# A two-layer gated attention transformer with product-key expert lookup

A Trainium2 kernel in Tile, and a series of changes to it. Each change is traced through the code, then its result is given.

`Net` emits one instruction stream from Python generators, which `weave` and `beside` interleave by estimated cost, for two layers and two groups of 256 tokens (g = 0 the latents, g = 1 the context). Weights arrive through five `raw` slots and are mostly split into a float32r high and low part, so that TensorE accumulates three products in PSUM; ScalarE and VectorE copy out, normalise and apply the modulation columns kept in `mods`. The context of layer 0 fetches its expert rows by indirect DMA on GpSimd, while the latents run through all 128 expert blocks with gates that `gbuild` makes from one-hot matmuls. Every on-chip buffer is a tagged slot in a pool, and the framework derives the semaphores from the reads and writes of each tile.

## The inputs

The reference program's inputs, by name, type and shape:

~~~text
x: float32 [1, 256, 1024]
c: float32 [1, 1024]
ctx: float32 [1, 256, 1024]
c_ctx: float32 [1024]
w_mod: float32 [2, 1024, 6144]
b_mod: float32 [2, 6144]
g_attn: float32 [2, 1024]
g_ffn: float32 [2, 1024]
w_in: float32 [2, 1024, 5280]
g_cq: float32 [2, 384]
g_ckv: float32 [2, 256]
w_uq: float32 [2, 384, 768]
w_ukv: float32 [2, 256, 1024]
g_qn: float32 [2, 64]
g_kn: float32 [2, 64]
sink: float32 [2, 8]
w_oa: float32 [2, 512, 1024]
w_ob: float32 [2, 512, 1024]
w_ow: float32 [2, 512, 1024]
w_o: float32 [2, 1024, 1024]
w_pq: float32 [2, 1024, 2048]
sub_keys: float32 [2, 8, 2, 128, 128]
peer_u: float32 [2, 16384, 1024]
peer_v: float32 [2, 16384, 1024]
g_final: float32 [1024]
~~~

## The kernel

This version passes the check below. Parts that the changes do not touch are left out, as marked.

~~~python
import numpy as np
import concourse.bass as bass
import concourse.tile as tile
from concourse import bacc, mybir
from concourse.bass_utils import run_bass_kernel_spmd
F32 = mybir.dt.float32
F32R = mybir.dt.float32r
BF16 = mybir.dt.bfloat16
F16 = mybir.dt.float16
U32 = mybir.dt.uint32
AF = mybir.ActivationFunctionType
OP = mybir.AluOpType
AX = mybir.AxisListType
PSUM = bass.MemoryType.PSUM
P = 128
T = 256
NTB = 2
D = 1024
KC = 8
L = 2
RAW, WHI = 5, 4
H = 8
EPS = 1e-6
NEG = -1e30
NKEY = 128
TOPK = 16
SW = (32, 32, 32, 32)
GR = 32
GSCALE = 32768.0
DIRECT = ((0, 0),)
K0, K1, K2 = 0.1, 0.5, 0.06
R0, R1, R2, R3 = 0.6, 0.30, 0.42, 0.9
PACKG = (1,)
UPS = (0.5, 0.45)
EARLY = True
PACKED = (("g_attn", KC), ("g_ffn", KC), ("g_cq", 3), ("g_ckv", 2), ("b_mod", 48), ("g_qn", 64), ("g_kn", 64), ("sink", 8))
PACK = [("cc", 2 * KC), ("ident", P), ("rope", 96 * NTB), ("g_final", KC)]
PACK += [(f"{nm}{l}", w) for l in range(L) for nm, w in PACKED]
ROWS = ((0, 1, 16, 0), (1, 2, 8, 16), (3, 2, 4, 32), (5, 3, 2, 40), (8, 8, 1, 46))
NCAND = 54
CHUNKS = (512, 416, 512, 512, 256)
class Dummy:
    def __getattr__(self, n):
        return self
    def __call__(self, *a, **k):
        return self
    def __getitem__(self, i):
        return self
    def __setitem__(self, i, v):
        pass
    def __iter__(self):
        return iter((self,) * 8)
class XView:
    def __init__(self, tiles):
        self.tiles = tiles
    def __call__(self, k):
        return self.tiles[k // 4][:, (k % 4) * T:(k % 4 + 1) * T]
class Engine:
    def __init__(self, net, real, key, base, rate):
        self.net, self.real, self.key, self.base, self.rate = net, real, key, base, rate
    def __getattr__(self, op):
        f = getattr(self.real, op)
        def run(*a, **k):
            o = a[0] if a else k["out"]
            n = 1
            for v in o.shape[1:]:
                n *= v
            if op in ("tensor_reduce", "max", "max_index"):
                n = 1
                for v in a[2 if op == "max_index" else 1].shape[1:]:
                    n *= v
            rate = self.rate
            if self.key == "V" and (op == "tensor_copy" or o.dtype == F16):
                rate *= 0.5
            if op == "indirect_dma_start":
                self.net.spend(self.key, 1.04)
                self.net.spend("D", 1.46)
            else:
                self.net.spend(self.key, self.base + rate * n)
            return f(*a, **k)
        return run
class Net:
    @classmethod
    def counter(cls):
        n = cls.__new__(cls)
        dm = Dummy()
        for a in ("tc", "nc", "d", "V", "S", "G", "PE", "cp", "wp", "big", "wk", "sm", "mm", "acc", "gains", "mods", "xd", "h2", "h32",
                  "ident", "iot4", "iot16", "ones", "mhalf", "rope", "mask", "silu", "htok", "g_final", "ga", "gbs", "h1", "ht", "pre"):
            setattr(n, a, dm)
        n.kvc = dm
        n.tk = (dm,) * 4
        n.tail = (((dm,) * 2,) * 2, dm)
        n.slot = {0: dm, 1: (dm, dm)}
        n.mx = {0: (dm,) * 7, 1: (dm,) * 7}
        n.uid = n.held = 0
        n.later = []
        n.early = None
        n.cnt = n
        return n
    def weave(self, *streams):
        act = []
        for s in streams:
            fn, a, b = s if isinstance(s, tuple) else (s, 0.0, 1.0)
            tot = sum(fn(self.cnt)) or 1.0
            act.append([a, a, (b - a) / tot, fn(self)])
        while act:
            e = min(act, key=lambda e: e[0])
            c = next(e[3], None)
            if c is None:
                act.remove(e)
                continue
            e[0] += c * e[2]
            yield c
    def beside(self, lead, gen, rate):
        due = 0.0
        for c in lead:
            yield c
            due += c * rate
            while due > 0.0:
                c2 = next(gen, None)
                if c2 is None:
                    due = -1e9
                else:
                    due -= c2
    def rest(self, n, gen, *fs):
        if n is not n.cnt:
            self.go(gen)
        yield 1.0
        for f in fs:
            yield from f(n)
    def paced(self, s, fn):
        def run(n):
            for c in fn(n):
                yield c * s
        return run
    def go(self, gen):
        for _ in gen:
            pass
    def __init__(self, tc, d, ctx):
# ... lines 140 to 152 left out
        self.G = Engine(self, nc.gpsimd, "G", 0.1, 0.0023)
        self.PE = nc.tensor
        pool = lambda name, **k: ctx.enter_context(tc.tile_pool(name=name, bufs=1, **k))
        self.cp = pool("cp")
# ... lines 157 to 160 left out
        self.mm = pool("mm", space=PSUM)
        self.acc = pool("acc", space=PSUM)
        self.later = []
        self.held = 0
        self.early = None
        self.uid = 0
    def nm(self, s):
        self.uid += 1
        return f"{s}_{self.uid}"
    def const(self, name, shape, dt=F32, src=None):
        t = self.cp.tile(shape, dt, tag=name, name=name)
        if src is not None:
            self.nc.sync.dma_start(t, src)
        return t
    def defer(self, fn):
        self.later.append(fn)
        self.held = 0
    def flush(self):
        fs, self.later = self.later, []
        for fn in fs:
            fn()
    def psum(self, acc=False):
        self.held += 1
        if self.held > 2:
            self.flush()
        if acc:
            return self.acc.tile([P, 512], F32, tag="acc", bufs=4, name=self.nm("acc"))
        return self.mm.tile([P, 512], F32, tag="mm", bufs=4, name=self.nm("mm"))
    BUFS = dict(t4=2, t2=1, p=2, pT=2, on=1, t1=3, sq=2, mt=2, oh=1, B=1, sk=2)
    def work(self, tag, shape, dt=F32):
        return self.wk.tile(shape, dt, tag=tag, name=self.nm(tag), bufs=self.BUFS[tag])
    def small(self, tag, shape, dt=F32):
        return self.sm.tile(shape, dt, tag=tag, name=self.nm(tag), bufs=2)
    SLACK = 4.0
    def spend(self, key, us):
        self.clk[key] = max(self.clk[key], max(self.clk.values()) - self.SLACK) + us
    def pick(self, **cost):
        now = max(self.clk.values()) - self.SLACK
        return min(cost, key=lambda e: max(self.clk[e], now) + cost[e])
    def copy(self, out, in_):
        if self is self.cnt or self.pick(S=0.6, V=0.62) == "S":
            self.S.activation(out, in_, AF.Copy)
        else:
            self.V.tensor_copy(out, in_)
    def load(self, src, n):
        t = self.wp.tile([P, 1024], F32, tag="raw", bufs=RAW, name=self.nm("raw"))
        self.nc.sync.dma_start(t[:, :n], src)
        if self is not self.cnt:
            self.spend("D", 0.00142 * n)
        return t
    def wsplit(self, src, widths=(512, 512)):
        w = self.load(src, sum(widths))
        out = []
        o = 0
        for n in widths:
            hi = self.wp.tile([P, 512], F32R, tag="whi", bufs=WHI, name=self.nm("whi"))
            lo = self.wp.tile([P, 512], F32R, tag="wlo", bufs=WHI, name=self.nm("wlo"))
            s = w[:, o:o + n]
            if self is self.cnt:
                out.append((hi, lo))
                continue
            if self.pick(S=0.2 + 0.00083 * n, V=0.4 + 0.00052 * n) == "S":
                self.S.activation(hi[:, :n], s, AF.Copy)
            else:
                self.V.tensor_copy(hi[:, :n], s)
            e = self.V if self.pick(V=0.07 + 0.00104 * n, G=0.1 + 0.0023 * n) == "V" else self.G
            e.tensor_tensor(lo[:, :n], s, hi[:, :n].bitcast(F32), OP.subtract)
            out.append((hi, lo))
            o += n
        self.flush()
        return out
    def mm3(self, out, lh, ll, rh, rl, start, stop):
        m = self.PE.matmul
        if self is not self.cnt:
            self.spend("P", 3 * max(rh.shape[-1], 256) / 2400)
        m(out, lh, rh, start=start, stop=False)
        m(out, lh, rl, start=False, stop=False)
        m(out, ll, rh, start=False, stop=stop)
    def mmw(self, out, w, rh, rl, nk):
        for k in range(nk):
            hi, lo = w[k // 4]
            ks = slice((k % 4) * P, (k % 4 + 1) * P)
            self.mm3(out, hi[:, ks], lo[:, ks], rh[:, k, :], rl[:, k, :], k == 0, k == nk - 1)
    def mmd(self, out, src, r, nk):
        w = self.load(src, nk * P)
        self.flush()
        if self is not self.cnt:
            self.spend("P", nk * 0.43)
        for k in range(nk):
            self.PE.matmul(out, w[:, k * P:(k + 1) * P], r[:, k, :], start=k == 0, stop=k == nk - 1)
    def hmm(self, out, src, g, direct=True):
        h = self.h2[g]
        if direct and self.h32.get(g) is not None:
            self.mmd(out, src, self.h32[g], KC)
        else:
            self.mmw(out, self.wsplit(src), h[:, 0], h[:, 1], KC)
    def rpow(self, ssq, n, dim):
        v = self.small("rp_v", [P, 8])
        r = self.small("rp_r", [P, 8])
        parts = ssq if isinstance(ssq, list) else [ssq]
        w = n // len(parts)
        for i, q in enumerate(parts):
            self.V.tensor_scalar(v[:, i * w:(i + 1) * w], q, 1.0 / dim, EPS, OP.mult, OP.add)
        self.G.tensor_tensor(r[:, :n], v[:, :n], self.mhalf[:, :n], OP.pow)
        return r
    def setup(self):
        d = self.d
        self.xd = {}
        for l in range(L + 1):
            for g in range(2):
                for st in range(2):
                    if l == 0 and st == 0:
                        self.xd[0, 0, g] = d["xT" if g == 0 else "cT"]
                    else:
                        self.xd[l, st, g] = self.tc.dram_tile([2, P, 4 * T], F32, name=f"xd{l}{st}{g}")
        self.htok = self.tc.dram_tile([P, D], F32, name="htok")
        pk = self.const("pk", [P, sum(w for _, w in PACK)], src=d["pk"])
        o = 0
        f = {}
# ... lines 280 to 282 left out
        self.gains = [{nm: f[f"{nm}{l}"] for nm, _ in PACKED} for l in range(L)]
        self.ident, self.g_final = f["ident"], f["g_final"]
        self.rope = f["rope"].rearrange("p (b e) -> p b e", b=NTB)
        cc = f["cc"]
        th = self.const("cth", [P, KC * 2])
        self.S.activation(th, cc, AF.Tanh, scale=0.5)
        self.V.scalar_tensor_tensor(th, th, 1.0, cc, OP.add, OP.mult)
        self.V.tensor_scalar(th, th, 0.5, None, OP.mult)
        self.silu = th.rearrange("p (n g) -> p n g", g=2)
        self.ones = self.const("ones", [P, P])
        self.V.memset(self.ones, 1.0)
        self.mhalf = self.const("mhalf", [P, 8])
        self.V.memset(self.mhalf, -0.5)
        self.mods = [self.const(f"mod{l}", [P, 48, 2]) for l in range(L)]
    def setup_more(self):
        d = self.d
        self.iot4 = self.const("iot4", [P, P, 4], F16)
        self.iot16 = self.const("iot16", [P, TOPK, TOPK], F16)
        io = self.work("t1", [P, P])
        self.nc.sync.dma_start(io, d["iota"])
        self.V.tensor_copy(self.iot4, io.unsqueeze(2).to_broadcast([P, P, 4]))
        self.V.tensor_copy(self.iot16, io[:, 0:TOPK].unsqueeze(1).to_broadcast([P, TOPK, TOPK]))
        self.mask = self.const("mask", [P, NTB, P], BF16)
        mk = self.work("t1", [P, NTB, P])
        self.nc.sync.dma_start(mk, d["mask"])
        self.V.tensor_copy(self.mask, mk)
        for l in range(L):
            c = self.gains[l]
            c["nsink"] = self.const(f"nsink{l}", [P, 8])
            self.V.tensor_scalar(c["nsink"], c["sink"], -1.0, None, OP.mult)
        yield 1.0
    def mod(self, l, lo, hi):
        m = self.mods[l]
        def turn(y, f):
            pt = self.psum()
            for j in range(4):
                self.PE.transpose(pt[:, j * 2:j * 2 + 2], y[0:2, j * P:(j + 1) * P], self.ident[0:2, 0:2])
            self.V.tensor_tensor(m[:, f:f + 4, :], pt[:, 0:8].rearrange("p (f g) -> p f g", g=2),
                                 self.gains[l]["b_mod"][:, f:f + 4].unsqueeze(2).to_broadcast([P, 4, 2]), OP.add)
        late = None
        for part in range(lo, hi):
            for n in range(2):
                ps = self.psum()
                for c in range(4):
                    w = self.load(self.d["w_mod"][self.MODS.index((l, part)), n, c], D)
                    self.flush()
                    for k2 in range(2):
                        k = c * 2 + k2
                        self.PE.matmul(ps[0:2, :], self.silu[:, k, :], w[:, k2 * 512:(k2 + 1) * 512], start=k == 0, stop=k == KC - 1)
                    if c == 1 and late:
                        turn(*late)
                        late = None
                    yield 1.5
                y = self.work("B", [P, 512])
                self.S.activation(y[0:2, :], ps[0:2, :], AF.Copy)
                late = (y, part * 8 + n * 4)
        turn(*late)
        yield 1.0
    MODS = [(0, p) for p in range(6)] + [(1, 0), (1, 1)]
    def mod_rows(self, l, lo, hi, gs=(0, 1)):
        m, V = self.mods[l], self.V
        cb = {}
        if len(gs) > 1:
            junk = self.big.tile([P, D], F32, tag="tk", name=self.nm("junk"))
        for g in gs:
            c = cb[g] = self.wk.tile([P, D], F32, tag=("ht", "gacc")[g], name=self.nm("cb"))
            self.nc.sync.dma_start(c, self.d["cv"][g].partition_broadcast(P))
            th = self.wp.tile([P, D], F32, tag="raw", bufs=RAW, name=self.nm("th"))
            self.S.activation(th, c, AF.Tanh, scale=0.5)
            V.scalar_tensor_tensor(c, th, 1.0, c, OP.add, OP.mult)
        for f in range(lo * 8, hi * 8):
            w = self.load(self.d["w_modT"][l, f], D)
            for g in gs:
                o = w
                if g != gs[-1]:
                    o = junk
                V.scalar_tensor_tensor(o, w, 0.5, cb[g], OP.mult, OP.mult, accum_out=m[:, f, g:g + 1])
            if f % 8 == 7:
                fs = slice(f - 7, f + 1)
                V.tensor_tensor(m[:, fs, gs[0]:gs[-1] + 1], m[:, fs, gs[0]:gs[-1] + 1],
                                self.gains[l]["b_mod"][:, fs].unsqueeze(2).to_broadcast([P, 8, len(gs)]), OP.add)
            yield 1.0
    def load_x(self, xd):
        t = []
        for i in range(2):
            w = self.work("t4", [P, 1024])
            self.nc.sync.dma_start(w, xd[i])
            t.append(w)
        return XView(t)
    def sumsq(self, ps, xk, k):
        sq = self.work("sq", [P, T])
        self.S.activation(sq, xk, AF.Square)
        for tb in range(NTB):
            self.PE.matmul(ps[tb][:, 0:1], sq[:, tb * P:(tb + 1) * P], self.ones[:, 0:1], start=k == 0, stop=k == KC - 1)
    def norm_r(self, x, ps=None):
        if ps is None:
            ps = [self.psum() for _ in range(NTB)]
            for k in range(KC):
                self.sumsq(ps, x(k), k)
        return self.norm_row(self.norm_inv(ps))
    def norm_inv(self, ps):
        return self.rpow([p[:, 0:1] for p in ps], 2, D)
    def norm_row(self, r, acc=False):
        rb = self.psum(acc)
        for tb in range(NTB):
            dg = self.work("t1", [P, P])
            self.V.tensor_scalar(dg, self.ident, r[:, tb:tb + 1], None, OP.mult)
            self.PE.matmul(rb[:, tb * P:(tb + 1) * P], self.ones, dg, start=True, stop=True)
        return rb
    def norm_mod(self, l, g, gname, ish, x=None, ps=None, htok=None, split=True, rb=None, h32=None):
# ... lines 393 to 399 left out
        h = self.big.tile([P, 2, KC, T], F32R, tag="h", bufs=2, name=self.nm("h")) if split else None
# ... lines 401 to 414 left out
        return h
    def proj(self, l, ch, h, lump=False):
        n = CHUNKS[ch]
        ps = [self.psum(not lump) for _ in range(NTB)]
# ... lines 419 to 445 left out
    def head_norm(self, ps, nh, gt, dst):
        jk = self.work("t2", [P, 512])
        self.S.activation(jk[:, :nh * 64], ps, AF.Square)
        ssq = self.small("hss", [P, 8])
        self.V.tensor_reduce(ssq[:, :nh], jk[:, :nh * 64].rearrange("p (h e) -> p h e", e=64), AX.X, OP.add)
        r = self.rpow(ssq[:, :nh], nh, 64)
        p3 = ps.rearrange("p (h e) -> p h e", e=64)
        self.V.tensor_tensor(dst, p3, r[:, :nh].unsqueeze(2).to_broadcast([P, nh, 64]), OP.mult)
        self.V.tensor_tensor(dst, dst, gt.unsqueeze(1).to_broadcast([P, nh, 64]), OP.mult)
    def rope_to(self, src, dst, tb, nh, half, off):
# ... lines 456 to 461 left out
        V = self.V
# ... lines 463 to 468 left out
    def heads_T(self, src, nb, dst, tb, scale=None):
        pt = self.psum()
        for j in range(nb):
            self.PE.transpose(pt[:, j * P:(j + 1) * P], src[:, j * P:(j + 1) * P], self.ident)
        o = dst[:, :, tb * P:(tb + 1) * P]
        i = pt[:, :nb * P].rearrange("p (j t) -> p j t", t=P)
        if scale is None:
            self.copy(o, i)
        else:
            self.S.activation(o, i, AF.Copy, scale=scale)
    def stats(self, l, g):
# ... lines 480 to 491 left out
        self.pre = (x, rb)
    def norm1(self, l, g, pre=False):
        x, rb = self.pre if pre else (None, None)
        self.h1[g] = self.norm_mod(l, g, "g_attn", 0, x, rb=rb)
        yield 1.0
    def project(self, l, g, kv_only=False, pre=False):
# ... lines 498 to 501 left out
        if not kv_only:
            f1 = self.big.tile([P, 8192], F32, tag="gbuf", bufs=2, name=self.nm("qkv"))
        if lat:
            kvt = f1[:, 4096:8192]
        else:
            kvt = self.big.tile([P, 4096], F32, tag="kvc", name=self.nm("kvc"))
# ... lines 508 to 514 left out
        if kv_only:
            ckT = self.wk.tile([P, 2, 2, T], F32R, tag="gacc", name=self.nm("ckT"))
        else:
            f2 = self.big.tile([P, 8192], F32R, tag="gbuf", bufs=2, name=self.nm("otm"))
# ... lines 519 to 522 left out
        krs = self.wk.tile([P, NTB, 32], F32, tag="krs", bufs=2, name=self.nm("krs"))
# ... lines 524 to 598 left out
    def attend(self, l, g, pre=False):
# ... lines 600 to 606 left out
        def both(f1, f2):
            def run(n):
                yield from f1(n)
                yield from f2(n)
            return run
# ... lines 612 to 621 left out
        xt = self.big.tile([P, 2, 4 * T], F32, tag="tk", name=self.nm("xt"))
# ... lines 623 to 639 left out
        if not lat:
            htok = [self.wk.tile([P, D], F32, tag=t, name=self.nm(t)) for t in ("ht", "gacc")]
        h32 = None
        if (l, g) in DIRECT:
            if g:
                h32 = self.big.tile([P, KC, T], F32, tag="h", bufs=2, name=self.nm("h32"))
# ... lines 646 to 670 left out
    def merge_branch(self, l, br, h, ot, m32, ms):
        V, S = self.V, self.S
# ... lines 673 to 687 left out
    def gates0(self, l):
        self.early = self.big.tile([P, KC, T], F32, tag="tk", name=self.nm("sg"))
# ... lines 690 to 697 left out
    def gated(self, pg, po, br, db, m32, ms, early):
        V, S = self.V, self.S
# ... lines 700 to 726 left out
    def attention(self, l, lat, nm, q, kvs, ot):
# ... lines 728 to 730 left out
        V, S, PE = self.V, self.S, self.PE
# ... lines 732 to 751 left out
        def transp(p):
            pt = self.psum()
            for j in range(nkb):
                PE.transpose(pt[:, j * P:(j + 1) * P], p[:, j * P:(j + 1) * P], self.ident)
            pT = self.work("pT", [P, 512])
            self.copy(pT[:, :nk], pt[:, :nk])
            return pT
        def values(o, hd, pT):
            for j in range(nkb):
                kv = kvs[j // NTB]
                if nm == "a":
                    v = kv["va"][:, j % NTB, hd * 64:(hd + 1) * 64]
                else:
                    v = kv["v" + nm][:, j % NTB, (hd % 2) * 64:(hd % 2) * 64 + 64]
                PE.matmul(o[:, hd * 64:(hd + 1) * 64], pT[:, j * P:(j + 1) * P], v, start=j == 0, stop=j == nkb - 1)
# ... lines 767 to 804 left out
    def topk(self, l, g, tok=False):
        V, S, PE, G = self.V, self.S, self.PE, self.G
        tk = self.big.tile([P, 2048], F32, tag="tk", name=self.nm("tk"))
# ... lines 808 to 810 left out
        def top16(vals, idx, src, tmp):
            V.max(vals[:, 0:8], src)
            V.max_index(idx[:, 0:8], vals[:, 0:8], src)
            V.match_replace(tmp, vals[:, 0:8], src, -3.0e38)
            V.max(vals[:, 8:16], tmp)
            V.max_index(idx[:, 8:16], vals[:, 8:16], tmp)
        qs = self.work("B", [P, 2, T])
        def score(hb, sk):
            ps = self.psum()
            for tb in range(NTB):
                PE.matmul(ps[:, tb * P:(tb + 1) * P], qs[:, hb % 2, tb * P:(tb + 1) * P], sk, start=True, stop=True)
            sc = self.work("t2", [P, NTB, P])
            S.activation(sc, ps[:, :T].rearrange("p (j e) -> p j e", e=P), AF.Copy)
            for tb in range(NTB):
                tmp = self.work("mt", [P, 256])
                top16(s12[tb][:, hb // 2, hb % 2, :], i12[tb][:, hb // 2, hb % 2, :], sc[:, tb, :], tmp[:, :P])
# ... lines 827 to 838 left out
        if tok:
            idx = self.wk.tile([P, NTB, P], U32, tag="gidx", name=self.nm("gidx"))
            gate = self.wk.tile([P, NTB, P], F32, tag="gate", name=self.nm("gate"))
            self.slot[g] = (idx, gate)
        else:
            self.slot[g] = self.big.tile([P, 4, T], F16, tag="slot", name=self.nm("slot"))
        self.tk = (tk, s12, i12, top16)
    def rank(self, g, tb, tok=False):
        V, S, PE = self.V, self.S, self.PE
# ... lines 848 to 894 left out
        if tok:
            idx, gate = self.slot[g]
            V.tensor_copy(gate[:, tb, :], e.rearrange("p h k -> p (h k)"))
            V.scalar_tensor_tensor(iv1, iv1, float(NKEY), iv0, OP.mult, OP.add)
            V.tensor_copy(idx[:, tb, :], iv1.rearrange("p h k -> p (h k)"))
            yield 1.0
            return
        slot = self.slot[g]
        pt = self.psum()
        for i, src in enumerate((iv0, iv1, e)):
            PE.transpose(pt[:, i * P:(i + 1) * P], src.rearrange("p h k -> p (h k)"), self.ident)
        tbs = slice(tb * P, (tb + 1) * P)
        S.activation(slot[:, 0:2, tbs], pt[:, 0:T].rearrange("p (i t) -> p i t", t=P), AF.Copy)
        S.activation(slot[:, 2, tbs], pt[:, T:T + P], AF.Copy, scale=GSCALE)
        V.scalar_tensor_tensor(slot[:, 3, tbs], pt[:, T:T + P], GSCALE, slot[:, 2, tbs], OP.mult, OP.subtract)
        yield 1.0
    def gbuild(self, slots, base, sw, gb, packed=False):
        V, S, PE = self.V, self.S, self.PE
        q4 = lambda a, n: a.rearrange("p (n q) -> p n q", q=4).unsqueeze(2).to_broadcast([P, 4, n, 4])
        for t0 in range(0, T, 16):
            ts = slice(t0, t0 + 16)
            A = self.work("t4", [P, 4, P, 4], F16)
            V.tensor_tensor(A, self.iot4.unsqueeze(1).to_broadcast([P, 4, P, 4]), q4(slots[:, 0, ts], P), OP.is_equal)
            o = self.work("oh", [P, 4, GR, 4], F16)
            V.tensor_tensor(o[:, :, :sw], self.iot4[:, base:base + sw].unsqueeze(1).to_broadcast([P, 4, sw, 4]), q4(slots[:, 1, ts], sw), OP.is_equal)
            B = self.work("B", [P, 2, 4, GR, 4], F16)
            for i in range(2):
                V.tensor_tensor(B[:, i, :, :sw], o[:, :, :sw], q4(slots[:, 2 + i, ts], sw), OP.mult)
            if packed:
                for t8 in range(0, 16, 8):
                    pg = self.psum().rearrange("p (t s i) -> p t s i", s=2, i=GR)
                    for t in range(t8, t8 + 8):
                        PE.matmul(pg[:, t - t8, :, :sw], A[:, t // 4, :, t % 4], B[:, :, t // 4, :sw, t % 4], start=True, stop=True)
                    o = gb[:, :sw, t0 + t8:t0 + t8 + 8]
                    S.activation(o, pg[:, :, 0, :sw].rearrange("p t i -> p i t"), AF.Copy)
                    V.tensor_tensor(o, o, pg[:, :, 1, :sw].rearrange("p t i -> p i t"), OP.add)
                yield 1.0
                continue
            pg = self.psum()
            for t in range(16):
                for i in range(2):
                    PE.matmul(pg[:, t * GR:t * GR + sw], A[:, t // 4, :, t % 4], B[:, i, t // 4, :sw, t % 4], start=i == 0, stop=i == 1)
            S.activation(gb[:, :sw, ts], pg[:, :16 * GR].rearrange("p (t i) -> p i t", i=GR)[:, :sw, :], AF.Copy)
            yield 1.0
    def gtile(self):
        return self.big.tile([P, GR, T], F32, tag="gbuf", bufs=2, name=self.nm("gb"))
    def up(self, l, b, ga, ahead=False):
        pa = self.psum()
        self.hmm(pa[:, :T], self.d["peer_u"][l, b], 0, ahead)
        self.late = b
        def fin():
            self.S.activation(ga, pa[:, :T], AF.Gelu)
            self.late = None
        self.defer(fin)
    def dense_start(self, l, *more):
        st = [self.big.tile([P, 16, T], F32, tag="kvc", name=self.nm("gast"))]
        if l == L - 1:
            st.append(self.big.tile([P, 16, T], F32, tag="h", bufs=2, name=self.nm("gast")))
# ... lines 953 to 957 left out
        def ups(n):
            for b in range(n0):
                if n is not n.cnt:
                    self.ga[b] = st[b // 16][:, b % 16, :]
                    self.up(l, b, self.ga[b], True)
                yield 2.6
        def gates(n):
            yield from n.topk(l, 0)
            for tb in range(NTB):
                yield from n.rank(0, tb)
            yield from n.gbuild(n.slot[0], 0, SW[0], self.gbs[0])
        yield from self.weave(gates, *more, (ups, UPS[l], 1.0))
    def dense(self, l):
        V, S, PE = self.V, self.S, self.PE
        slots = self.slot[0]
        self.h32 = {}
        acc = [[self.psum(True) for _ in range(2)] for _ in range(NTB)]
        base = [sum(SW[:i]) for i in range(len(SW) + 1)]
        ga, gbs = self.ga, self.gbs
        last = l == L - 1
        xt = self.big.tile([P, 2, 4, T], F32, tag="tk", name=self.nm("xt"))
        for n in range(2):
            self.nc.sync.dma_start(xt[:, n].rearrange("p k t -> p (k t)"), self.xd[l, 1, 0][n])
        def down(b, gb, bi):
            if self.late == b:
                self.flush()
            w = self.work("mt", [P, T])
            V.scalar_tensor_tensor(w, gb[:, bi, :], 1.0 / GSCALE, ga.pop(b), OP.mult, OP.mult)
            whl = self.work("pT", [P, 2, T], F32R)
            wh, wl = whl[:, 0, :], whl[:, 1, :]
            S.activation(wh, w, AF.Copy)
            V.tensor_tensor(wl, w, wh.bitcast(F32), OP.subtract)
            v = self.wsplit(self.d["peer_v"][l, b])
            for tb in range(NTB):
                ts = slice(tb * P, (tb + 1) * P)
                for n in range(2):
                    self.mm3(acc[tb][n], wh[:, ts], wl[:, ts], v[n][0], v[n][1], b == 0, b == NKEY - 1)
        def blocks(i):
            def run(n):
                for bi in range(SW[i]):
                    b = base[i] + bi
                    c = 2.6
                    if n is not n.cnt:
                        nx = max(ga, default=-1) + 1
                        if nx < NKEY and nx <= b + 2:
                            if nx % 2 == 0:
                                self.gp = self.work("p", [P, 2, T])
                            ga[nx] = self.gp[:, nx % 2, :]
                            self.up(l, nx, ga[nx])
                        down(b, gbs[i], bi)
                    yield 5.2 if b > (16 if l == 0 and not EARLY else 32) else 2.6
# ... lines 1009 to 1012 left out
                def build(n, i=i):
                    if n is not n.cnt:
                        gbs.append(self.gtile())
                    yield from n.gbuild(slots, base[i + 1], SW[i + 1], gbs[-1], l in PACKG)
# ... lines 1017 to 1019 left out
    def dense_end(self, l):
        last = l == L - 1
        acc, xt = self.tail
        ys = self.gtile().rearrange("p b t -> p (b t)")
        ys = [[ys[:, i * 512:(i + 1) * 512] for i in (n, 2 + n)] for n in range(2)]
        for n in range(2):
            for tb in range(NTB):
                self.copy(ys[n][tb], acc[tb][n])
        ps = [self.psum(True) for _ in range(NTB)]
        for n in range(2):
            for tb in range(NTB):
                self.peer_residual(l, 0, tb, n, ys[n][tb], xt[:, n, :, tb * P:(tb + 1) * P])
                yield 3.0
            for k in range(4):
                self.sumsq(ps, xt[:, n, k, :], n * 4 + k)
        yield 5.0
        x = XView([xt[:, n].rearrange("p k t -> p (k t)") for n in range(2)])
        if last:
            self.final(x, ps)
            return
        for n in range(2):
            self.nc.sync.dma_start(self.xd[l + 1, 0, 0][n], xt[:, n].rearrange("p k t -> p (k t)"))
        self.h1[0] = self.norm_mod(l + 1, 0, "g_attn", 0, x, ps)
        yield 9.0
    def peer_residual(self, l, g, tb, n, y, x):
        pt = self.psum()
        for j in range(4):
            self.PE.transpose(pt[:, j * P:(j + 1) * P], y[:, j * P:(j + 1) * P], self.ident)
        for j in range(4):
            f = 40 + n * 4 + j
            self.V.scalar_tensor_tensor(x[:, j, :], pt[:, j * P:(j + 1) * P], self.mods[l][:, f:f + 1, g], x[:, j, :], OP.mult, OP.add)
    def gather(self, l):
        V, S, G = self.V, self.S, self.G
        idx, gate = self.slot[1]
        ring = self.big.tile([P, 4, D], F32, tag="h", bufs=2, name=self.nm("ring"))
        seq = [(tb, part, s) for tb in range(NTB) for part in range(2) for s in range(P)]
        def fetch(i):
            if self is self.cnt:
                return
            tb, part, s = seq[i]
            src = self.d["u_rows"] if part == 0 else self.d["peer_v"][l].rearrange("b p d -> (b p) d")
            G.indirect_dma_start(out=ring[:, i % 4, :], out_offset=None, in_=src,
                                 in_offset=bass.IndirectOffsetOnAxis(ap=idx[:, tb, s:s + 1], axis=0))
        for i in range(4):
            fetch(i)
        for i, (tb, part, s) in enumerate(seq):
            if part == 0 and s == 0:
                ht = self.ht
                if tb:
                    ht = self.wk.tile([P, D], F32, tag="ht", name=self.nm("ht"))
                    self.nc.sync.dma_start(ht, self.htok)
                a = self.wk.tile([P, P], F32, tag="gaa", name=self.nm("gaa"))
            if tb == 0 and part == 1 and s == P - 8:
                assert self is self.cnt or min(self.ga) >= 16
                xc = self.big.tile([P, 2, 4, T], F32, tag="kvc", name=self.nm("xc"))
# ... lines 1075 to 1077 left out
            r = ring[:, i % 4, :]
            if part == 0:
                V.scalar_tensor_tensor(r, r, 1.0, ht, OP.mult, OP.mult, accum_out=a[:, s:s + 1])
                if s == P - 1:
                    S.activation(a, a, AF.Gelu)
                    V.tensor_tensor(a, a, gate[:, tb, :], OP.mult)
            elif s == 0:
                acc = self.wk.tile([P, D], F32, tag="gacc", name=self.nm("gacc"))
                V.tensor_scalar(acc, r, a[:, 0:1], None, OP.mult)
            else:
                V.scalar_tensor_tensor(acc, r, a[:, s:s + 1], acc, OP.mult, OP.add)
            if i + 4 < len(seq):
                fetch(i + 4)
            if part == 1 and s == P - 1:
                for n in range(2):
                    self.peer_residual(l, 1, tb, n, acc[:, n * 512:(n + 1) * 512], xc[:, n, :, tb * P:(tb + 1) * P])
            yield 1.0
    def final(self, x, ps):
        gf = self.g_final
        rb = self.norm_r(x, ps)
        for k in range(KC):
            self.V.scalar_tensor_tensor(x(k), x(k), gf[:, k:k + 1], rb[:, :T], OP.mult, OP.mult)
            if k % 4 == 3:
                self.nc.sync.dma_start(self.d["out"][k // 4], x.tiles[k // 4])
    def run(self):
        self.setup()
        def seq(*fs):
            def run(n):
                for f in fs:
                    yield from f(n)
            return run
        go = lambda *s: self.go(self.weave(*s))
        f = lambda name, *a, **k: lambda n: getattr(n, name)(*a, **k)
        go(f("mod", 0, 0, 2), (f("stats", 0, 1), 0.2, 0.7))
        self.go(self.norm1(0, 1, True))
        go((f("mod", 0, 2, 5), 0.04, 0.9), seq(f("project", 0, 1), f("attend", 0, 1)),
           (f("setup_more"), 0.1, 0.2), (f("norm1", 0, 0), 0.5, 0.6))
        ctx = seq(self.paced(K0, f("topk", 0, 1, tok=True)), self.paced(K1, f("rank", 1, 0, tok=True)),
                  lambda n: n.weave((f("rank", 1, 1, tok=True), 0.0, K2), f("gather", 0)))(self)
        for rate, fs in ((R0, (lambda n: n.weave(seq(f("project", 0, 0), f("attend", 0, 0)), seq(f("mod", 0, 5, 6), f("mod", 1, 0, 2))),)), (R1, (f("dense_start", 0),)), (R2, (f("dense", 0),))):
            self.go(self.beside(seq(*fs)(self), ctx, rate))
        self.go(self.dense_end(0))
        self.go(self.beside(self.project(1, 0, pre=True), ctx, R3))
        go(f("gates0", 1), lambda n: self.rest(n, ctx, f("norm1", 1, 1, True), f("project", 1, 1, kv_only=True)))
        go(f("attend", 1, 0, pre=True), (f("mod_rows", 1, 2, 6, (0,)), 0.0, 0.9))
        self.go(self.dense_start(1))
        self.go(self.dense(1))
        self.go(self.dense_end(1))
IN_NAMES = ("xT", "cT", "pk", "iota", "mask", "w_mod", "w_modT", "cv", "w_in0", "w_in1", "w_in2", "w_in3", "w_in4", "w_g", "w_ukv", "w_uq",
            "w_br", "w_o", "w_pq", "subk", "peer_u", "u_rows", "peer_v")
def layout(x, c, ctx, c_ctx, w_mod, b_mod, g_attn, g_ffn, w_in, g_cq, g_ckv, w_uq, w_ukv, g_qn, g_kn, sink, w_oa, w_ob,
           w_ow, w_o, w_pq, sub_keys, peer_u, peer_v, g_final):
    f = lambda a: np.ascontiguousarray(np.asarray(a))
    w_in, w_mod, w_oa, w_ob, w_ow, w_o, w_pq = map(f, (w_in, w_mod, w_oa, w_ob, w_ow, w_o, w_pq))
    col = lambda a: f(f(a).reshape(L, -1, P).transpose(0, 2, 1))
    feat = lambda a: f(f(a).reshape(T, 2, 4, P).transpose(1, 3, 2, 0).reshape(2, P, 4 * T))
    i = {}
    i["xT"] = feat(x)
    i["cT"] = feat(ctx)
    pk = {"ident": np.eye(P, dtype=np.float32)}
    i["iota"] = np.tile(np.arange(P, dtype=np.float32), (P, 1))
    r = np.repeat(np.arange(T // 64, dtype=np.float32), 64)
    cl = np.tile(np.arange(64, dtype=np.float32), T // 64)
    tabs = []
    for rot in (32, 64):
        nf = rot // 4
        inv = (np.float32(10000.0) ** (-np.arange(nf, dtype=np.float32) / np.float32(nf))).astype(np.float32)
        ang = np.concatenate([r[:, None] * inv, cl[:, None] * inv], axis=1)
        tabs += [np.cos(ang), np.sin(ang)]
    rope = np.concatenate(tabs, axis=1).astype(np.float32)
    pk["rope"] = rope.reshape(NTB, P, 96).transpose(1, 0, 2).reshape(P, -1)
    a = np.arange(P)
    m0 = np.where(a[None, :] <= a[:, None], 0.0, NEG).astype(np.float32)
    m1 = np.where(a[:, None] <= a[None, :], 0.0, NEG).astype(np.float32)
    i["mask"] = f(np.stack([m0, m1], axis=1))
    pk["cc"] = np.stack([f(c).reshape(KC, P), f(c_ctx).reshape(KC, P)], axis=-1).transpose(1, 0, 2).reshape(P, -1)
    colblocks = lambda w, nb: f(w.reshape(L, -1, P, nb, P).transpose(0, 3, 2, 1, 4).reshape(L, nb, P, -1))
    i["w_mod"] = f(np.stack([w_mod[l, :, p * D:(p + 1) * D].reshape(4, 2, P, 2, 512).transpose(3, 0, 2, 1, 4).reshape(2, 4, P, 1024)
                             for l, p in Net.MODS]))
    i["w_modT"] = f(w_mod.transpose(0, 2, 1).reshape(L, 48, P, D))
    i["cv"] = np.stack([f(c).reshape(D), f(c_ctx).reshape(D)])
    for nm, v in (("g_attn", g_attn), ("g_ffn", g_ffn), ("g_cq", g_cq), ("g_ckv", g_ckv), ("b_mod", b_mod)):
        pk.update({f"{nm}{l}": col(v)[l] for l in range(L)})
    perm = np.array([h for j in range(4) for h in (j, j + 4)])
    for nm, v in (("g_qn", g_qn), ("g_kn", g_kn), ("sink", f(sink)[:, perm])):
        pk.update({f"{nm}{l}": np.tile(f(v)[l], (P, 1)) for l in range(L)})
    hp = (perm[:, None] * 64 + np.arange(64)[None, :]).reshape(-1)
    off = np.cumsum([0, 384, 256, 32, 512, 128, 128, 512, 128, 128])
    s = [np.arange(off[j], off[j] + n) for j, n in enumerate((384, 256, 32, 512, 128, 128, 512, 128, 128, 3072))]
    cols = (np.concatenate([s[0], s[4]]), np.concatenate([s[1], s[7], s[2]]), s[3][hp], s[6][hp],
            np.concatenate([s[5], s[8]]))
    for j, cidx in enumerate(cols):
        n = len(cidx)
        i[f"w_in{j}"] = f(w_in[:, :, cidx].reshape(L, 4, 2, P, n).transpose(0, 1, 3, 2, 4).reshape(L, 4, P, 2 * n))
    i["w_g"] = colblocks(f(w_in[:, :, s[9]]), 24)
    ukv = f(w_ukv).reshape(L, 2, P, H, 2, 64).transpose(0, 1, 2, 4, 3, 5)
    i["w_ukv"] = f(ukv.transpose(0, 3, 1, 2, 4, 5).reshape(L, 2, 2, P, 512))
    uq = f(w_uq).reshape(L, 3, P, H, 96)
    i["w_uq"] = f(np.concatenate([uq[..., :64].reshape(L, 3, P, 512), uq[..., 64:].reshape(L, 3, P, 256)], axis=-1))
    br = np.stack([colblocks(w_oa, KC), colblocks(f(w_ob[:, hp]), KC), colblocks(f(w_ow[:, hp]), KC)], axis=1)
    i["w_br"] = br
    i["w_o"] = colblocks(w_o, KC)
    i["w_pq"] = colblocks(w_pq, 16)
    i["subk"] = f(f(sub_keys).reshape(L, 16, P, P).transpose(0, 1, 3, 2))
    i["peer_u"] = f(f(peer_u).reshape(L, NKEY, NKEY, KC, P).transpose(0, 2, 4, 3, 1).reshape(L, NKEY, P, D))
    i["u_rows"] = f(f(peer_u[0]).reshape(NKEY, NKEY, D).transpose(1, 0, 2)).reshape(NKEY * NKEY, D)
    i["peer_v"] = f(f(peer_v).reshape(L, NKEY, NKEY, D).transpose(0, 2, 1, 3))
    pk["g_final"] = f(g_final).reshape(KC, P).T
    i["pk"] = f(np.concatenate([pk[nm] for nm, _ in PACK], axis=1))
    return i
def unfeat(a):
    return np.ascontiguousarray(a.reshape(2, P, 4, T).transpose(3, 0, 2, 1)).reshape(1, T, D)
def body(tc, d):
    from contextlib import ExitStack
    with ExitStack() as ctx:
        Net(tc, d, ctx).run()
def kernel(**inputs):
    ins = layout(**inputs)
    nc = bacc.Bacc("TRN2", target_bir_lowering=False, num_devices=1)
    d = {}
    arrays = {}
    for k in IN_NAMES:
        d[k] = nc.dram_tensor(f"{k}_dram", ins[k].shape, mybir.dt.from_np(ins[k].dtype), kind="ExternalInput").ap()
        arrays[f"{k}_dram"] = ins[k]
    d["out"] = nc.dram_tensor("out_dram", (2, P, 4 * T), F32, kind="ExternalOutput").ap()
    with tile.TileContext(nc) as tc:
        body(tc, d)
    nc.finalize()
    r = run_bass_kernel_spmd(nc, [arrays], core_ids=[0])
    return (unfeat(r.results[0]["out_dram"]))
~~~

## The check

Each version is built for the chip and then run in the instruction-level simulator with its race detector on. The run must end, and the outputs must be finite and agree with the reference within bounds. A version can fail by a data race (a PSUM bank conflict among them), a semaphore race, a deadlock, NaN or inf, wrong values, a read of memory that it has not written, or a refusal by the build. The simulator fills memory that was never written with NaN and refuses most reads of bytes that still belong to an earlier tile. Tile gives a tile its slot at its first write; tiles of one tag take their slots in the order in which the code first writes them, while other ready work may be reordered; a deadlock over slots is found when the kernel is built.

## Change 1, to the kernel above

~~~diff
--- before.py
+++ after.py
@@ -333,7 +333,7 @@
                         turn(*late)
                         late = None
                     yield 1.5
-                y = self.work("B", [P, 512])
+                y = self.work("t2", [P, 512])
                 self.S.activation(y[0:2, :], ps[0:2, :], AF.Copy)
                 late = (y, part * 8 + n * 4)
         turn(*late)
@@ -1114,7 +1114,7 @@
            (f("setup_more"), 0.1, 0.2), (f("norm1", 0, 0), 0.5, 0.6))
         ctx = seq(self.paced(K0, f("topk", 0, 1, tok=True)), self.paced(K1, f("rank", 1, 0, tok=True)),
                   lambda n: n.weave((f("rank", 1, 1, tok=True), 0.0, K2), f("gather", 0)))(self)
-        for rate, fs in ((R0, (lambda n: n.weave(seq(f("project", 0, 0), f("attend", 0, 0)), seq(f("mod", 0, 5, 6), f("mod", 1, 0, 2))),)), (R1, (f("dense_start", 0),)), (R2, (f("dense", 0),))):
+        for rate, fs in ((R0, (f("project", 0, 0), f("attend", 0, 0))), (R1, (f("dense_start", 0),)), (R2, (f("dense", 0),))):
             self.go(self.beside(seq(*fs)(self), ctx, rate))
         self.go(self.dense_end(0))
         self.go(self.beside(self.project(1, 0, pre=True), ctx, R3))
~~~

The change moves `y` in `mod` from the `B` tag to `t2` and drops `mod(0, 5, 6)` and `mod(1, 0, 2)` from the weave beside `project` and `attend`. Two things are to be checked: whether the single `t2` slot passes between `y` and its other users without a cyclic wait, and whether every column of `mods` that `peer_residual` and `norm_mod` read is written beforehand.

`y` takes the one `t2` slot when `self.S.activation(y[0:2, :], ps[0:2, :], AF.Copy)` writes it, and gives it back after the four transposes of `turn`, at most one `yield 1.5` later. With the two later calls gone, no `y` is written beside `score`, whose `sc` also lives in `t2`. What decides lies at the second place.

`mod(l, lo, hi)` writes columns `lo * 8` to `hi * 8 - 1` of `mods[l]`. The calls left are `mod(0, 0, 2)` and `mod(0, 2, 5)`, which cover columns 0 to 39 of `mods[0]`. `mod_rows(1, 2, 6, (0,))` covers columns 16 to 47 of `mods[1]`. Columns 0 to 15 of `mods[1]`, needed from part 0 on by `self.norm_mod(l + 1, 0, "g_attn", 0, x, ps)`, have no writer.

Columns 40 to 47 of `mods[0]`, read by `peer_residual`, are missing too. That read also needs `pt`, filled from finished expert sums. A read of those columns of `mods[1]` has no producer to wait for; where `norm_mod`, whose body is left out, combines them with gains alone, nothing holds it behind the experts, and it meets unwritten bytes first.

Verdict: it reads memory that it has not written, or goes out of bounds.

Result: the version read memory that it had not written, or went out of bounds.

~~~text
RuntimeError: Attempt to read data for sbuf tensor mod1_100 (id: 11) accessed memory that's uninitialized
~~~

## Change 2, to the kernel above

This one passes the check and is taken as given; some later changes start from it.

~~~diff
--- before.py
+++ after.py
@@ -85,7 +85,7 @@
         n = cls.__new__(cls)
         dm = Dummy()
         for a in ("tc", "nc", "d", "V", "S", "G", "PE", "cp", "wp", "big", "wk", "sm", "mm", "acc", "gains", "mods", "xd", "h2", "h32",
-                  "ident", "iot4", "iot16", "ones", "mhalf", "rope", "mask", "silu", "htok", "g_final", "ga", "gbs", "h1", "ht", "pre"):
+                  "ident", "iot4", "iot16", "ones", "mhalf", "rope", "mask", "silu4", "htok", "g_final", "ga", "gbs", "h1", "ht", "pre"):
             setattr(n, a, dm)
         n.kvc = dm
         n.tk = (dm,) * 4
@@ -288,7 +288,11 @@
         self.S.activation(th, cc, AF.Tanh, scale=0.5)
         self.V.scalar_tensor_tensor(th, th, 1.0, cc, OP.add, OP.mult)
         self.V.tensor_scalar(th, th, 0.5, None, OP.mult)
-        self.silu = th.rearrange("p (n g) -> p n g", g=2)
+        self.silu4 = self.const("silu4", [P, KC * 4 + 64], F32R)
+        s4 = self.silu4[:, 0:KC * 4].rearrange("p (n s) -> p n s", s=2)
+        self.V.memset(self.silu4[:, KC * 4:].bitcast(F32), 0.0)
+        self.V.tensor_copy(s4[:, :, 0], th)
+        self.V.tensor_tensor(s4[:, :, 1], th, s4[:, :, 0].bitcast(F32), OP.subtract)
         self.ones = self.const("ones", [P, P])
         self.V.memset(self.ones, 1.0)
         self.mhalf = self.const("mhalf", [P, 8])
@@ -316,29 +320,34 @@
         def turn(y, f):
             pt = self.psum()
             for j in range(4):
-                self.PE.transpose(pt[:, j * 2:j * 2 + 2], y[0:2, j * P:(j + 1) * P], self.ident[0:2, 0:2])
-            self.V.tensor_tensor(m[:, f:f + 4, :], pt[:, 0:8].rearrange("p (f g) -> p f g", g=2),
+                self.PE.transpose(pt[:, j * 4:j * 4 + 4], y[0:4, j * P:(j + 1) * P], self.ident[0:4, 0:4])
+            self.V.tensor_reduce(m[:, f:f + 4, :], pt[:, 0:16].rearrange("p (f g s) -> p f g s", g=2, s=2), AX.X, OP.add)
+            self.V.tensor_tensor(m[:, f:f + 4, :], m[:, f:f + 4, :],
                                  self.gains[l]["b_mod"][:, f:f + 4].unsqueeze(2).to_broadcast([P, 4, 2]), OP.add)
         late = None
         for part in range(lo, hi):
             for n in range(2):
-                ps = self.psum()
-                for c in range(4):
-                    w = self.load(self.d["w_mod"][self.MODS.index((l, part)), n, c], D)
-                    self.flush()
-                    for k2 in range(2):
-                        k = c * 2 + k2
-                        self.PE.matmul(ps[0:2, :], self.silu[:, k, :], w[:, k2 * 512:(k2 + 1) * 512], start=k == 0, stop=k == KC - 1)
-                    if c == 1 and late:
-                        turn(*late)
-                        late = None
-                    yield 1.5
-                y = self.work("B", [P, 512])
-                self.S.activation(y[0:2, :], ps[0:2, :], AF.Copy)
-                late = (y, part * 8 + n * 4)
+                for half in range(2):
+                    ps = self.psum()
+                    for j in range(2):
+                        c = half * 2 + j
+                        w = self.wsplit(self.d["w_mod"][l, part, n, c])
+                        for k2 in range(2):
+                            k = c * 2 + k2
+                            for i in range(2):
+                                self.PE.matmul(ps[0:68, :], self.silu4[:, k * 4:k * 4 + 68], w[k2][i], start=j + k2 + i == 0,
+                                               stop=j + k2 + i == 3)
+                    if half == 0:
+                        if late:
+                            turn(*late)
+                        y = self.work("B", [P, 512])
+                        self.copy(y[0:4, :], ps[0:4, :])
+                        yield 3.0
+                    else:
+                        self.V.tensor_tensor(y[0:4, :], y[0:4, :], ps[0:4, :], OP.add)
+                        late = (y, part * 8 + n * 4)
+                        yield 3.0
         turn(*late)
-        yield 1.0
-    MODS = [(0, p) for p in range(6)] + [(1, 0), (1, 1)]
     def mod_rows(self, l, lo, hi, gs=(0, 1)):
         m, V = self.mods[l], self.V
         cb = {}
@@ -1110,11 +1119,11 @@
         f = lambda name, *a, **k: lambda n: getattr(n, name)(*a, **k)
         go(f("mod", 0, 0, 2), (f("stats", 0, 1), 0.2, 0.7))
         self.go(self.norm1(0, 1, True))
-        go((f("mod", 0, 2, 5), 0.04, 0.9), seq(f("project", 0, 1), f("attend", 0, 1)),
+        go((f("mod_rows", 0, 2, 6), 0.04, 0.7), (f("mod_rows", 1, 0, 2), 0.7, 0.95), seq(f("project", 0, 1), f("attend", 0, 1)),
            (f("setup_more"), 0.1, 0.2), (f("norm1", 0, 0), 0.5, 0.6))
         ctx = seq(self.paced(K0, f("topk", 0, 1, tok=True)), self.paced(K1, f("rank", 1, 0, tok=True)),
                   lambda n: n.weave((f("rank", 1, 1, tok=True), 0.0, K2), f("gather", 0)))(self)
-        for rate, fs in ((R0, (lambda n: n.weave(seq(f("project", 0, 0), f("attend", 0, 0)), seq(f("mod", 0, 5, 6), f("mod", 1, 0, 2))),)), (R1, (f("dense_start", 0),)), (R2, (f("dense", 0),))):
+        for rate, fs in ((R0, (f("project", 0, 0), f("attend", 0, 0))), (R1, (f("dense_start", 0),)), (R2, (f("dense", 0),))):
             self.go(self.beside(seq(*fs)(self), ctx, rate))
         self.go(self.dense_end(0))
         self.go(self.beside(self.project(1, 0, pre=True), ctx, R3))
@@ -1152,8 +1161,7 @@
     i["mask"] = f(np.stack([m0, m1], axis=1))
     pk["cc"] = np.stack([f(c).reshape(KC, P), f(c_ctx).reshape(KC, P)], axis=-1).transpose(1, 0, 2).reshape(P, -1)
     colblocks = lambda w, nb: f(w.reshape(L, -1, P, nb, P).transpose(0, 3, 2, 1, 4).reshape(L, nb, P, -1))
-    i["w_mod"] = f(np.stack([w_mod[l, :, p * D:(p + 1) * D].reshape(4, 2, P, 2, 512).transpose(3, 0, 2, 1, 4).reshape(2, 4, P, 1024)
-                             for l, p in Net.MODS]))
+    i["w_mod"] = f(w_mod[0, :, :2 * D].reshape(4, 2, P, 2, 2, 512).transpose(3, 4, 0, 2, 1, 5).reshape(1, 2, 2, 4, P, 1024))
     i["w_modT"] = f(w_mod.transpose(0, 2, 1).reshape(L, 48, P, D))
     i["cv"] = np.stack([f(c).reshape(D), f(c_ctx).reshape(D)])
     for nm, v in (("g_attn", g_attn), ("g_ffn", g_ffn), ("g_cq", g_cq), ("g_ckv", g_ckv), ("b_mod", b_mod)):
~~~

## Change 3, on top of change 2

~~~diff
--- before.py
+++ after.py
@@ -320,9 +320,8 @@
         def turn(y, f):
             pt = self.psum()
             for j in range(4):
-                self.PE.transpose(pt[:, j * 4:j * 4 + 4], y[0:4, j * P:(j + 1) * P], self.ident[0:4, 0:4])
-            self.V.tensor_reduce(m[:, f:f + 4, :], pt[:, 0:16].rearrange("p (f g s) -> p f g s", g=2, s=2), AX.X, OP.add)
-            self.V.tensor_tensor(m[:, f:f + 4, :], m[:, f:f + 4, :],
+                self.PE.transpose(pt[:, j * 2:j * 2 + 2], y[0:2, j * P:(j + 1) * P], self.ident[0:2, 0:2])
+            self.V.tensor_tensor(m[:, f:f + 4, :], pt[:, 0:8].rearrange("p (f g) -> p f g", g=2),
                                  self.gains[l]["b_mod"][:, f:f + 4].unsqueeze(2).to_broadcast([P, 4, 2]), OP.add)
         late = None
         for part in range(lo, hi):
~~~

The change makes `turn` transpose two rows of `y` per block instead of four and add `b_mod` directly, without the `tensor_reduce` over `s`. Two things are to be checked: whether `pt[:, 0:8]` is fully written by the four transposes before it is read, and whether rows 0 and 1 of `y` hold the complete sums for the two values of `g`.

Each transpose writes `pt[:, j * 2:j * 2 + 2]` for j from 0 to 3, and `self.ident[0:2, 0:2]` fits the two rows of `y`. That is four times two columns, exactly the `pt[:, 0:8]` that the `tensor_tensor` reads afterwards. The first place holds.

`silu4` keeps column `k * 4 + g * 2 + s`, because `s4[:, :, 0]` is the rounded value and `s4[:, :, 1]` the remainder of each (k, g). Those columns become rows of `ps` and then of `y`: row 0 is g = 0 rounded, row 1 is g = 0 remainder, row 2 is g = 1 rounded, row 3 is g = 1 remainder. Rows 0 and 1 both belong to g = 0.

The rearrange with `g=2` names row 1 as g = 1. So `m[:, f, 1]` becomes a rounding residue of the latents' product plus `b_mod`, while rows 2 and 3 are computed and dropped. `mod(0, 0, 2)` supplies the parts with which `norm1(0, 1, True)` modulates the context. All that layer 0 derives from the context is then wrong by whole terms.

Verdict: it gives wrong values.

Result: the version gave wrong values.

~~~text
output 0 (1, 256, 1024): relative error 1.072e+00 (under 2e-2 is asked for); farthest at (0, 59, 344): -17.275320053100586 for 10.61123275756836
~~~

## Change 4, on top of change 2

This one passes the check and is taken as given; later changes start from it.

~~~diff
--- before.py
+++ after.py
@@ -33,6 +33,7 @@
 PACKG = (1,)
 UPS = (0.5, 0.45)
 EARLY = True
+PLAIN = (0,)
 PACKED = (("g_attn", KC), ("g_ffn", KC), ("g_cq", 3), ("g_ckv", 2), ("b_mod", 48), ("g_qn", 64), ("g_kn", 64), ("sink", 8))
 PACK = [("cc", 2 * KC), ("ident", P), ("rope", 96 * NTB), ("g_final", KC)]
 PACK += [(f"{nm}{l}", w) for l in range(L) for nm, w in PACKED]
@@ -164,6 +165,7 @@
         self.held = 0
         self.early = None
         self.uid = 0
+        self.lean = False
     def nm(self, s):
         self.uid += 1
         return f"{s}_{self.uid}"
@@ -219,11 +221,11 @@
             if self is self.cnt:
                 out.append((hi, lo))
                 continue
-            if self.pick(S=0.2 + 0.00083 * n, V=0.4 + 0.00052 * n) == "S":
+            if self.lean or self.pick(S=0.2 + 0.00083 * n, V=0.4 + 0.00052 * n) == "S":
                 self.S.activation(hi[:, :n], s, AF.Copy)
             else:
                 self.V.tensor_copy(hi[:, :n], s)
-            e = self.V if self.pick(V=0.07 + 0.00104 * n, G=0.1 + 0.0023 * n) == "V" else self.G
+            e = self.V if self.lean or self.pick(V=0.07 + 0.00104 * n, G=0.1 + 0.0023 * n) == "V" else self.G
             e.tensor_tensor(lo[:, :n], s, hi[:, :n].bitcast(F32), OP.subtract)
             out.append((hi, lo))
             o += n
@@ -990,6 +992,16 @@
         def down(b, gb, bi):
             if self.late == b:
                 self.flush()
+            if l in PLAIN:
+                w = self.work("pT", [P, T])
+                V.scalar_tensor_tensor(w, gb[:, bi, :], 1.0 / GSCALE, ga.pop(b), OP.mult, OP.mult)
+                v = self.load(self.d["peer_v"][l, b], D)
+                self.flush()
+                for tb in range(NTB):
+                    ts = slice(tb * P, (tb + 1) * P)
+                    for n in range(2):
+                        PE.matmul(acc[tb][n], w[:, ts], v[:, n * 512:(n + 1) * 512], start=b == 0, stop=b == NKEY - 1)
+                return
             w = self.work("mt", [P, T])
             V.scalar_tensor_tensor(w, gb[:, bi, :], 1.0 / GSCALE, ga.pop(b), OP.mult, OP.mult)
             whl = self.work("pT", [P, 2, T], F32R)
@@ -1123,8 +1135,10 @@
            (f("setup_more"), 0.1, 0.2), (f("norm1", 0, 0), 0.5, 0.6))
         ctx = seq(self.paced(K0, f("topk", 0, 1, tok=True)), self.paced(K1, f("rank", 1, 0, tok=True)),
                   lambda n: n.weave((f("rank", 1, 1, tok=True), 0.0, K2), f("gather", 0)))(self)
+        self.lean = True
         for rate, fs in ((R0, (f("project", 0, 0), f("attend", 0, 0))), (R1, (f("dense_start", 0),)), (R2, (f("dense", 0),))):
             self.go(self.beside(seq(*fs)(self), ctx, rate))
+        self.lean = False
         self.go(self.dense_end(0))
         self.go(self.beside(self.project(1, 0, pre=True), ctx, R3))
         go(f("gates0", 1), lambda n: self.rest(n, ctx, f("norm1", 1, 1, True), f("project", 1, 1, kv_only=True)))
~~~

## Change 5, on top of change 4

~~~diff
--- before.py
+++ after.py
@@ -86,7 +86,7 @@
         n = cls.__new__(cls)
         dm = Dummy()
         for a in ("tc", "nc", "d", "V", "S", "G", "PE", "cp", "wp", "big", "wk", "sm", "mm", "acc", "gains", "mods", "xd", "h2", "h32",
-                  "ident", "iot4", "iot16", "ones", "mhalf", "rope", "mask", "silu4", "htok", "g_final", "ga", "gbs", "h1", "ht", "pre"):
+                  "ident", "iot2", "iot16", "ones", "mhalf", "rope", "mask", "silu4", "htok", "g_final", "ga", "gbs", "h1", "ht", "pre"):
             setattr(n, a, dm)
         n.kvc = dm
         n.tk = (dm,) * 4
@@ -302,11 +302,11 @@
         self.mods = [self.const(f"mod{l}", [P, 48, 2]) for l in range(L)]
     def setup_more(self):
         d = self.d
-        self.iot4 = self.const("iot4", [P, P, 4], F16)
+        self.iot2 = self.const("iot2", [P, P, 2], F16)
         self.iot16 = self.const("iot16", [P, TOPK, TOPK], F16)
         io = self.work("t1", [P, P])
         self.nc.sync.dma_start(io, d["iota"])
-        self.V.tensor_copy(self.iot4, io.unsqueeze(2).to_broadcast([P, P, 4]))
+        self.V.tensor_copy(self.iot2, io.unsqueeze(2).to_broadcast([P, P, 2]))
         self.V.tensor_copy(self.iot16, io[:, 0:TOPK].unsqueeze(1).to_broadcast([P, TOPK, TOPK]))
         self.mask = self.const("mask", [P, NTB, P], BF16)
         mk = self.work("t1", [P, NTB, P])
@@ -921,21 +921,21 @@
         yield 1.0
     def gbuild(self, slots, base, sw, gb, packed=False):
         V, S, PE = self.V, self.S, self.PE
-        q4 = lambda a, n: a.rearrange("p (n q) -> p n q", q=4).unsqueeze(2).to_broadcast([P, 4, n, 4])
+        q4 = lambda a, n: a.rearrange("p (n q) -> p n q", q=2).unsqueeze(2).to_broadcast([P, 8, n, 2])
         for t0 in range(0, T, 16):
             ts = slice(t0, t0 + 16)
-            A = self.work("t4", [P, 4, P, 4], F16)
-            V.tensor_tensor(A, self.iot4.unsqueeze(1).to_broadcast([P, 4, P, 4]), q4(slots[:, 0, ts], P), OP.is_equal)
-            o = self.work("oh", [P, 4, GR, 4], F16)
-            V.tensor_tensor(o[:, :, :sw], self.iot4[:, base:base + sw].unsqueeze(1).to_broadcast([P, 4, sw, 4]), q4(slots[:, 1, ts], sw), OP.is_equal)
-            B = self.work("B", [P, 2, 4, GR, 4], F16)
+            A = self.work("t4", [P, 8, P, 2], F16)
+            V.tensor_tensor(A, self.iot2.unsqueeze(1).to_broadcast([P, 8, P, 2]), q4(slots[:, 0, ts], P), OP.is_equal)
+            o = self.work("oh", [P, 8, GR, 2], F16)
+            V.tensor_tensor(o[:, :, :sw], self.iot2[:, base:base + sw].unsqueeze(1).to_broadcast([P, 8, sw, 2]), q4(slots[:, 1, ts], sw), OP.is_equal)
+            B = self.work("B", [P, 2, 8, GR, 2], F16)
             for i in range(2):
                 V.tensor_tensor(B[:, i, :, :sw], o[:, :, :sw], q4(slots[:, 2 + i, ts], sw), OP.mult)
             if packed:
                 for t8 in range(0, 16, 8):
                     pg = self.psum().rearrange("p (t s i) -> p t s i", s=2, i=GR)
                     for t in range(t8, t8 + 8):
-                        PE.matmul(pg[:, t - t8, :, :sw], A[:, t // 4, :, t % 4], B[:, :, t // 4, :sw, t % 4], start=True, stop=True)
+                        PE.matmul(pg[:, t - t8, :, :sw], A[:, t // 2, :, t % 2], B[:, :, t // 2, :sw, t % 2], start=True, stop=True)
                     o = gb[:, :sw, t0 + t8:t0 + t8 + 8]
                     S.activation(o, pg[:, :, 0, :sw].rearrange("p t i -> p i t"), AF.Copy)
                     V.tensor_tensor(o, o, pg[:, :, 1, :sw].rearrange("p t i -> p i t"), OP.add)
@@ -944,7 +944,7 @@
             pg = self.psum()
             for t in range(16):
                 for i in range(2):
-                    PE.matmul(pg[:, t * GR:t * GR + sw], A[:, t // 4, :, t % 4], B[:, i, t // 4, :sw, t % 4], start=i == 0, stop=i == 1)
+                    PE.matmul(pg[:, t * GR:t * GR + sw], A[:, t // 2, :, t % 2], B[:, i, t // 2, :sw, t % 2], start=i == 0, stop=i == 1)
             S.activation(gb[:, :sw, ts], pg[:, :16 * GR].rearrange("p (t i) -> p i t", i=GR)[:, :sw, :], AF.Copy)
             yield 1.0
     def gtile(self):
@@ -1113,6 +1113,10 @@
                 for n in range(2):
                     self.peer_residual(l, 1, tb, n, acc[:, n * 512:(n + 1) * 512], xc[:, n, :, tb * P:(tb + 1) * P])
             yield 1.0
+    def after(self, ins):
+        if self is not self.cnt and self.mark is not None:
+            self.tc.add_manual_dep(ins.ins, self.mark.ins.name,
+                                   mybir.DependencyInfo(mybir.DependencyClass.NoSync, mybir.DependencyReason.DATA), reason="pace")
     def final(self, x, ps):
         gf = self.g_final
         rb = self.norm_r(x, ps)
~~~

The change regroups the one-hot tiles in `gbuild` from four tokens to two, replaces `iot4` with `iot2`, and adds a method `after`. Two things are to be checked: whether `A`, `o` and `B` place each token where the matmuls of both branches index it, and whether no executed path still needs `iot4` or reaches `self.mark` before it is set.

`q4` now splits the 16 tokens of `ts` into 8 groups of 2, so token t sits at group t // 2, position t % 2. `A` is [P, 8, P, 2], and its element (t // 2, i, t % 2) compares the value i of `iot2` with slot 0 of token t. `o` and `B` keep the same group and position around sw = 32 columns. The packed branch reads `A[:, t // 2, :, t % 2]` and `B[:, :, t // 2, :sw, t % 2]`, two planes of 32 that match `pg[:, t - t8, :, :sw]`. The other branch reads one plane, `B[:, i, t // 2, :sw, t % 2]`. The tiles keep 2048, 512 and 1024 fp16 elements per partition, so their slots do not grow.

`iot4` was made in `setup_more` and read twice in `gbuild`. The diff renames the tile, its copy, both reads and the entry in `counter` that the cost pass uses. `after` is a new method; the diff adds no call of it, and the version it starts from has no such method to call. `self.mark` is therefore never evaluated.

Verdict: it passes the check.

Result: the version passed the check.
